# A change to a kernel

A Trainium2 kernel in Tile. Each change is traced through the code before it is run; then its result is given, and at the end why.

## The inputs

From the reference program:

~~~python
D_MODEL = 1024
BATCH = 1
SEQ = 512
DEPTH = 2
WINDOWS = (128, 512, 2048)
DILATIONS = (1, 4, 16)
N_GROUPS = 3
HEADS_PER_GROUP = 8
HEAD_DIM = 128
N_ATTN_HEADS = N_GROUPS * HEADS_PER_GROUP
ATTN_OUT_WIDTH = HEADS_PER_GROUP * HEAD_DIM
QKV_WIDTH = N_GROUPS * 3 * HEADS_PER_GROUP * HEAD_DIM
NUM_BUCKETS = 32
MAX_DISTANCE = 2048
LRU_WIDTH = D_MODEL
LRU_BLOCKS = 4
LRU_BLOCK_WIDTH = LRU_WIDTH // LRU_BLOCKS
LRU_CONV_WIDTH = 4
LRU_C = 8.0
D_FF = 3 * D_MODEL
FFN_CONV_WIDTH = 3
RMS_EPS = 1e-6
NEG_INF = -1e30
N_ATTN_LAYERS = (DEPTH + 1) // 2
N_LRU_LAYERS = DEPTH // 2
kernel_name = "hybrid_dilated_attn_rglru_convffn"
_drawn_inputs = setup_inputs
def setup_inputs(seed: int = 0) -> dict:
    key = jax.random.key(seed)
    ks = jax.random.split(key, 32)
    f32 = jnp.float32
    nrm = lambda k, shape, s: jax.random.normal(k, shape, f32) * s
    gain = lambda k: 1.0 + 0.05 * jax.random.normal(k, (DEPTH, D_MODEL), f32)
    a_target = jax.random.uniform(ks[20], (N_LRU_LAYERS, LRU_WIDTH), f32, 0.9, 0.999)
    p = a_target ** (1.0 / LRU_C)
    lam = jnp.log(p) - jnp.log1p(-p)
    return {
        "x": nrm(ks[0], (BATCH, SEQ, D_MODEL), 1.0),
        "norm_mix_pre": gain(ks[1]),
        "norm_mix_post": gain(ks[2]),
        "norm_ffn_pre": gain(ks[3]),
        "norm_ffn_post": gain(ks[4]),
        "rel_bias": nrm(ks[5], (NUM_BUCKETS, N_ATTN_HEADS), 0.5),
        "attn_w_qkv": nrm(ks[6], (N_ATTN_LAYERS, D_MODEL, QKV_WIDTH), D_MODEL ** -0.5),
        "attn_w_o": nrm(ks[7], (N_ATTN_LAYERS, ATTN_OUT_WIDTH, D_MODEL), ATTN_OUT_WIDTH ** -0.5),
        "lru_w_in": nrm(ks[8], (N_LRU_LAYERS, D_MODEL, 2 * LRU_WIDTH), D_MODEL ** -0.5),
        "lru_conv_w": nrm(ks[9], (N_LRU_LAYERS, LRU_CONV_WIDTH, LRU_WIDTH), LRU_CONV_WIDTH ** -0.5),
        "lru_conv_b": nrm(ks[10], (N_LRU_LAYERS, LRU_WIDTH), 0.02),
        "lru_ga_w": nrm(ks[11], (N_LRU_LAYERS, LRU_BLOCKS, LRU_BLOCK_WIDTH, LRU_BLOCK_WIDTH), LRU_BLOCK_WIDTH ** -0.5),
        "lru_ga_b": nrm(ks[12], (N_LRU_LAYERS, LRU_BLOCKS, LRU_BLOCK_WIDTH), 0.02),
        "lru_gx_w": nrm(ks[13], (N_LRU_LAYERS, LRU_BLOCKS, LRU_BLOCK_WIDTH, LRU_BLOCK_WIDTH), LRU_BLOCK_WIDTH ** -0.5),
        "lru_gx_b": nrm(ks[14], (N_LRU_LAYERS, LRU_BLOCKS, LRU_BLOCK_WIDTH), 0.02),
        "lru_lambda": lam,
        "lru_w_out": nrm(ks[15], (N_LRU_LAYERS, LRU_WIDTH, D_MODEL), LRU_WIDTH ** -0.5),
        "ffn_w_up": nrm(ks[16], (DEPTH, D_MODEL, 2 * D_FF), D_MODEL ** -0.5),
        "ffn_conv_w": nrm(ks[17], (DEPTH, FFN_CONV_WIDTH, 2 * D_FF), FFN_CONV_WIDTH ** -0.5),
        "ffn_conv_b": nrm(ks[18], (DEPTH, 2 * D_FF), 0.02),
        "ffn_w_down": nrm(ks[19], (DEPTH, D_FF, D_MODEL), D_FF ** -0.5),
    }
def setup_inputs(seed=0):
    import zlib
    import numpy as np
    out = dict(_drawn_inputs(seed))
    spreads = {}
    factors = {'lru_ga_b': 28.589, 'lru_gx_b': 8.0}
    for name, (base, spread) in spreads.items():
        noise = np.random.default_rng([zlib.crc32(name.encode()), seed]).standard_normal(out[name].shape)
        drawn = base * np.exp(spread * noise) if base else spread * noise
        out[name] = __import__('jax').numpy.asarray(drawn.astype(out[name].dtype))
    for name, factor in factors.items():
        out[name] = (out[name] * factor).astype(out[name].dtype)
    return out
~~~

## The kernel

This version passes the check below. Parts that the changes do not touch are left out, as marked.

~~~python
import math
from contextlib import ExitStack
import numpy as np
import concourse.bass as bass
import concourse.tile as tile
from concourse import mybir
from concourse.masks import make_identity
from concourse._compat import with_exitstack
F32 = mybir.dt.float32
F32R = mybir.dt.float32r
I32 = mybir.dt.int32
AF = mybir.ActivationFunctionType
ALU = mybir.AluOpType
AX = mybir.AxisListType
P = 128
S = 512
D = 1024
KD = D // P
HEADS = 8
HD = 128
D_FF = 3 * D
EPS = 1e-6
NEG = -1e30
BUCKETS = 32
MAX_DISTANCE = 2048
SCALE = HD**-0.5
TOE = 384
W_UNITS = 8
RAW_BUFS = 2
SLOTS = {"gate": 1, "pair": 2}
ADDED = ("first", "sum", "first1", "sum1", "mix")
PIECES = {"first": 0, "first1": 0, "gate": 1}
GEN_BUFS = 29
TOE_BUFS = 3
CP_PAD = 8
WARM = 14
PAIRS = [([0, 1], False), ([2, 3], True), ([4, 5], True), ([6, 7], False), ([8, 9], False), ([10, 11], False)]
DOWN_FROM = 6
DOWN_UNITS = 2
DOWN_AT = (3, 5, 6, 7, 8, 9, 12, 13, 15, 16, 17, 18, 19, 22)
WIDE_STEPS = (1, 3, 1, 2)
TOKEN_PACE = (1, 1, 1, 1, 1, 1, 1, 1)
SHORT_ORDER = [
    ([0, 1], [0, 1, 2]), ([0], [3]), ([2, 3], [0]), ([1], [3]), ([2, 3], [1]), ([2], [2, 3]), ([3], [2, 3]),
]
LAST_ORDER = [
    ([0, 1], [0, 1, 2]), ([2], [0]), ([0], [3]), ([1], [3]), ([3], [0]), ([2, 3], [1]), ([2], [2, 3]), ([3], [2, 3]),
]
VALUE_STEPS = [("l", 1, 1), ("l", 2, 0), ("l", 2, 1), ("l", 3, 0), ("l", 3, 1), ("s", 0, 0)]
VALUE_STEPS += [("s", 0, 2), ("s", 0, 3), ("s", 1, 0), ("s", 1, 1), ("s", 1, 2), ("s", 1, 3)]
def _bucket(dist):
    max_exact = BUCKETS // 2
    d = np.maximum(dist, 1).astype(np.float64)
    large = max_exact + (
        np.log(d / max_exact) / np.log(MAX_DISTANCE / max_exact) * (BUCKETS - max_exact)
    ).astype(np.int32)
    large = np.minimum(large, BUCKETS - 1)
    return np.where(dist < max_exact, dist, large).astype(np.int32)
# ... lines 59 to 107 left out
):
    nc = tc.nc
    ctx.enter_context(tc.manual_schedule())
    cp = ctx.enter_context(tc.tile_pool(name="cp", bufs=1))
    twice = cp.tile([P, CP_PAD], F32, tag="pad", name="pad")
    htp = ctx.enter_context(tc.tile_pool(name="htp", bufs=1))
    wp = ctx.enter_context(tc.tile_pool(name="wp", bufs=W_UNITS))
    gp = ctx.enter_context(tc.tile_pool(name="gp", bufs=GEN_BUFS))
    sp = ctx.enter_context(tc.tile_pool(name="sp", bufs=8))
    pp = ctx.enter_context(tc.tile_pool(name="pp", bufs=8, space=bass.MemoryType.PSUM))
    dp = ctx.enter_context(tc.tile_pool(name="dp", bufs=1, space=bass.MemoryType.DRAM))
    uid = [0]
    def nm(s):
        uid[0] += 1
        return f"{s}{uid[0]}"
    def gen(dt=F32, s="g"):
        return gp.tile([P, 512], dt, tag="g", name=nm(s))
    def psum(s="ps"):
        return pp.tile([P, 512], F32, tag="ps", name=nm(s))
    def small(cols, s="s"):
        return sp.tile([P, cols], F32, tag=f"s{cols}", name=nm(s))
    mm = nc.tensor.matmul
    ident = cp.tile([P, P], F32, tag="ident", name="ident")
    make_identity(nc, ident)
    xs_sb = []
    def load_x(t, cuts=1, src=None):
        xt = htp.tile([P, D], F32, tag="x", name=nm("x"), bufs=8)
        n = D // cuts
        for i in range(cuts):
            c = slice(i * n, (i + 1) * n)
            nc.sync.dma_start(xt[:, c], (x[0, t * P : (t + 1) * P, :] if src is None else src)[:, c])
        return xt
    def gains(*srcs, eng=nc.gpsimd):
        g = cp.tile([P, 2, D], F32, tag="gain", name=nm("gain"))
        for i, (src, layer) in enumerate(srcs):
            row = src[layer]
            eng.dma_start(g[:, i, :], bass.AP(tensor=row.tensor, offset=row.offset, ap=[[0, P], [1, D]]))
        return [g[:, i, :] for i in range(2)]
    def split(hi, lo, raw):
        nc.scalar.activation(hi, raw, AF.Copy)
        nc.vector.tensor_tensor(lo, raw, hi.bitcast(F32), op=ALU.subtract)
    plan, splits = [], []
    state = {"raw": 0, "free": RAW_BUFS, "at": 0, "live": 0, "next": 0, "rows": False, "hold": False, "slots": 4}
    raws, units, late = {}, {}, []
    sides, first_tiles = [], []
    total = {"open": True, "tile": None, "cols": 0, "next": 0}
    finished, after, todo = set(), {}, {}
    def add(kind, kd, cols, srcs, behind=None, own=True):
        n = len(plan)
        plan.append((kind, kd, cols, srcs))
        todo[n] = 0
        if kind in ADDED:
            after[n] = behind
        if own:
            for j in range(PIECES.get(kind, 2)):
                split_next(n, j)
        return n
    def split_next(i, j):
        splits.append((i, j))
        todo[i] += 1
# ... lines 168 to 170 left out
        if kind in ("halves", "last"):
# ... lines 172 to 178 left out
        if kind in SLOTS:
# ... lines 180 to 184 left out
    def pump(limit=2, now=False):
        for _ in range(limit):
            i, j = splits[state["at"]] if state["at"] < len(splits) else (None, 0)
            if i in raws and state["live"] < W_UNITS:
# ... lines 189 to 192 left out
                hi, lo = (
                    wp.tile([P] + list(raw.shape[1:]), F32R, tag=t, name=nm("w" + t)) for t in ("hi", "lo")
# ... lines 195 to 211 left out
    def low_parts():
        for i, j, lo, raw, hi in late:
            nc.vector.tensor_tensor(lo, raw, hi.bitcast(F32), op=ALU.subtract)
            done_reading(i, j)
        late.clear()
    def done_reading(i, j):
        finished.add((i, j))
        todo[i] -= 1
        if todo[i]:
            return
        kind = plan[i][0]
        if kind in SLOTS:
            state["slots"] += SLOTS[kind]
        elif kind not in ADDED:
            state["free"] += 1
# ... lines 227 to 243 left out
    def add_up(i):
        kind, kd, cols, srcs = plan[i]
        if total["tile"] is None or total["cols"] != cols:
            total["cols"] = cols
            total["tile"] = cp.tile([P, 512 // cols, 4, cols], F32, tag="gain", name=nm("sum"))
# ... lines 249 to 259 left out
    def load():
        i = state["raw"]
        kind, kd, cols, srcs = plan[i]
        if kind in SLOTS:
            n = SLOTS[kind]
            raw = [htp.tile([P, kd // n, cols], F32, tag="x", name=nm("raw"), bufs=8) for _ in range(n)]
            state["slots"] -= n
        else:
            raw = wp.tile([P, kd, cols], F32, tag="raw", name=nm("raw"), bufs=RAW_BUFS)
# ... lines 269 to 286 left out
    def chunk():
        i = state["next"]
        state["next"] += 1
        return i
    def take(i, j):
        while (i, j) not in units:
            before = state["live"]
            pump(1, True)
            if before == state["live"]:
                low_parts()
                loads()
                pump(1, True)
            assert before != state["live"], (i, j, plan[i][0], state, splits[state["at"]], total["open"])
        if any((i, j) == key[:2] for key in late):
            low_parts()
        return units[i, j]
    def done(n=1):
        state["live"] -= n
    def side(steps, delay=1, late=False):
        sides.append([delay, steps, late])
    def tick():
        run_sides(False)
        if not state["hold"]:
            pump(1 if state["live"] >= W_UNITS - 2 else 2)
        if state["rows"]:
            low_parts()
            loads()
        run_sides(True)
    def run_sides(late):
        for s in list(sides):
            if s[2] != late:
                continue
            s[0] -= 1
            if s[0] <= 0:
                try:
                    s[0] = next(s[1])
                except StopIteration:
                    sides.remove(s)
    def drain():
        while sides:
            tick()
    def corner_of(w, i, c0):
        return w[i * 512 : i * 512 + 512, c0 : c0 + 256].rearrange("(k p) c -> p k c", p=P)
    def w_cols(w, c0, kind="feat", own=True):
        return add(kind, KD, 256, [(w[:, c0 : c0 + 256].rearrange("(k p) c -> p k c", p=P), KD)], own=own)
    def w_value(w, *cuts):
        for i in range(2):
            w_quarter("value", w, i, cuts)
    def w_quarter(kind, w, i, cuts, behind=None):
        rows = w[i * 512 : (i + 1) * 512, :]
        srcs = [(rows[:, c0 : c0 + n].rearrange("(k p) c -> p k c", p=P), n) for c0, n in cuts]
        return add(kind, 4, 512, srcs, behind)
    def w_rows(w, r0, kind="rows"):
        add(kind, 2, D, [(w[r0 : r0 + 256, :].rearrange("(k p) c -> p k c", p=P), 2)])
# ... lines 341 to 355 left out
        before.update(mix=(mix, 0), sum=(more, 0))
    PASSES = [(0, 0), (0, 1), (1, 0)]
    def mm3(dst, l, r, start, stop):
        for n, (a, b) in enumerate(PASSES):
            mm(dst, l[a], r[b], start=start and n == 0, stop=stop and n == 2)
    def rms(parts, before=None, after=None):
        ss, b, v, y, q = small(2), small(1), small(1), small(1), small(1)
        for i, h in enumerate(parts):
# ... lines 364 to 377 left out
    def root_table():
        one = small(1)
        nc.scalar.activation(one, ident[:, 0:1], AF.Sqrt)
    def halves(ap):
        return [ap[:, 0:512], ap[:, 512:1024]]
    def new_hT():
        return tuple(htp.tile([P, KD, S], F32R, tag=f"hT{i}", name=nm(f"hT{i}")) for i in range(2))
    def prenorm(t, hT, g, wait):
        xh, gh = halves(xs_sb[t]), halves(g)
        xs = [gen(s="xs") for _ in range(2)]
        def gained(i):
            nc.vector.tensor_tensor(xs[i], xh[i], gh[i], op=ALU.mult)
        y, q = rms(xh, lambda: gained(0), lambda: gained(1))
        for i in range(2):
            nc.vector.tensor_scalar(xs[i], xs[i], y, q, op0=ALU.mult, op1=ALU.mult)
        yield wait
        transposed(t, xs, hT)
    def transposed(t, xs, hT, parts=(0, 1)):
        for i in parts:
            ps = psum("tr")
            for k in range(4):
                nc.tensor.transpose(ps[:, k * P : (k + 1) * P], xs[i][:, k * P : (k + 1) * P], ident)
            ps3 = ps.rearrange("p (k c) -> p k c", k=4)
            hi = hT[0][:, 4 * i : 4 * i + 4, t * P : (t + 1) * P]
            lo = hT[1][:, 4 * i : 4 * i + 4, t * P : (t + 1) * P]
            nc.scalar.activation(hi, ps3, AF.Copy)
            nc.vector.tensor_tensor(lo, ps3, hi.bitcast(F32), op=ALU.subtract)
    def first_norm(tiles, g):
        n = len(tiles)
        ss, b, v, y, q = (small(2)[:, :n] for _ in range(5))
# ... lines 408 to 435 left out
        yield xs
    def postnorm(t, banks, g, final):
        xh, gh = halves(xs_sb[t]), halves(g)
        u = [gen(s="post") for _ in range(2)]
        def gained(i):
            nc.vector.tensor_tensor(u[i], banks[i], gh[i], op=ALU.mult)
        y, q = rms(banks, lambda: gained(0), lambda: gained(1))
        nc.vector.tensor_tensor(y, y, q, op=ALU.mult)
        for i in range(2):
            nc.vector.scalar_tensor_tensor(xh[i], u[i], y, xh[i], op0=ALU.mult, op1=ALU.add)
            if final:
                nc.sync.dma_start(out[0, t * P : (t + 1) * P, i * 512 : (i + 1) * 512], xh[i])
    def norms(t, banks, post_g, pre_g, hT, spill, extra):
        state["hold"] = t >= 2
        if extra:
# ... lines 451 to 461 left out
    def feat(W, hT, dst, n0, n1):
        for k in range(KD):
            mm3(
                dst[:, n0:n1],
                [w[:, k, :] for w in W],
                [h[:, k, n0:n1] for h in hT],
                k == 0,
                k == KD - 1,
            )
    def corner(hT, i, j):
        return lambda a: hT[a][:, 4 * i : 4 * i + 4, j * 256 : (j + 1) * 256]
    def token_sums(hT):
# ... lines 474 to 480 left out
        def make(pace):
            pace = iter(pace)
            prior, rest = None, []
            for name in (3, 2, 4, 1):
                hi, lo = (htp.tile([P, 4, 256], F32R, tag="x", name=nm("T"), bufs=8) for _ in range(2))
                made[name] = hi, lo
                parts = [(corner(hT, *ij)(x).bitcast(F32), sg) for ij, sg in terms_of[name] for x in range(2)]
                if name in (3, 1):
                    first = parts.pop(0)[0]
                    prior = [first[:, 2 * h : 2 * h + 2] for h in range(2)]
                r = [gen(s="run").rearrange("p (k c) -> p k c", k=2) for _ in range(2)]
                for h in range(2):
                    k = slice(2 * h, 2 * h + 2)
                    a = prior[h]
                    for b, sg in parts:
                        nc.vector.tensor_tensor(r[h], a, b[:, k], op=ALU.add if sg > 0 else ALU.subtract)
                        a = r[h]
                    nc.scalar.activation(hi[:, k], r[h], AF.Copy)
                    for f in rest:
                        f()
                    rest = [
                        lambda k=k, a=a, hi=hi, lo=lo: nc.vector.tensor_tensor(
                            lo[:, k], a, hi[:, k].bitcast(F32), op=ALU.subtract
                        )
                    ]
                    yield next(pace)
                prior = r
            rest[0]()
        return (lambda name: lambda a: made[name][a]), make
    def product(banks, act):
        i = chunk()
        while plan[i][0] == "first":
            i = chunk()
        for j in range(2):
            W = take(i, j)
            for u in range(2):
                for k in range(2):
                    for n, (a, b) in enumerate(PASSES):
                        mm(
                            banks[u],
                            act(a)[:, 2 * j + k, u * P : (u + 1) * P],
                            W[b][:, k, :],
                            start=(j, k, n) == (0, 0, 0),
                            stop=(j, k, n) == (1, 1, 2),
                        )
            done()
    def two(s="vq"):
        return [psum(s) for _ in range(2)]
    def each(dst, a, b, op):
        for u in range(2):
            nc.vector.tensor_tensor(dst[u], a[u], b[u], op=op)
    def feat_tiles(n, hT, sink, halves=False, between=None, at=None):
        if halves:
            ids = [chunk() for _ in range(n)]
            W = {}
            banks = [psum() for _ in range(2 * n)]
            for hf in range(2):
                for j in range(2 * n):
                    if not hf:
                        W[j] = take(ids[j // 2], j % 2)
                    feat(W[j], hT, banks[j], hf * 256, hf * 256 + 256)
                    if hf:
                        done()
                        sink(j, banks[j])
                    tick()
            return
        for c in range(n):
            i = chunk() if at is None else at
            for m in range(2):
                ps = psum()
                feat(take(i, m), hT, ps, 0, S)
                done()
                sink(2 * c + m, ps)
                tick()
                if between:
                    between()
    def rows_proj(nchunks, act, order, post, pre, spill=None, extra=None, begin=None):
        A = {}
        seq = []
        for _, cs in order:
            seq += [k for c in cs for k in (2 * c, 2 * c + 1) if k not in seq]
        def prep(n):
            for k in seq[:n]:
                a = None if k in A else act(k)
                if a:
                    A[k] = a
        def run():
            return rows_run(nchunks, A, prep, seq, order, post, pre, spill, extra, begin)
        return prep, run
    def rows_run(nchunks, A, prep, seq, order, post, pre, spill, extra, begin):
        total.update(open=False, tile=None)
        post_g, pre_g = gains(*[g for g in (post, pre) if g is not None])
        if begin:
            begin()
        hT = new_hT() if pre is not None else None
        W, banks = {}, {}
# ... lines 577 to 580 left out
        for tiles, chunks in order:
# ... lines 582 to 615 left out
    def act_split(srcs):
        def f(k):
            if isinstance(srcs, dict) and k not in srcs:
                return None
            hi, lo = gen(F32R, "ahi"), gen(F32R, "alo")
            split(hi, lo, srcs[k])
            return hi, lo
        return f
    def column_rows(parts):
        n = sum(c for _, c in parts)
        st = gen(s="st")
        at = 0
        for src, c in parts:
            nc.sync.dma_start(st[at : at + c, :P], src)
            at += c
        return st, n
    def columns(st, n):
        ps = psum("cols")
        nc.tensor.transpose(ps[:, :n], st[:n, :P], ident[:n, :n])
        res = cp.tile([P, n], F32, tag=f"cols{n}", name=nm("cols"), bufs=4 if n == 96 else 1)
        nc.vector.tensor_copy(res, ps[:, :n])
        return res
    ffn_cols, lru_cols = {}, []
    def feature_rows():
        v = lambda r: r.rearrange("(j p) -> j p", p=P)
        v2 = lambda r: r.rearrange("n (j p) -> (n j) p", p=P)
        yield column_rows(
            [(v(lru_conv_w[0, k]), 8) for k in range(4)]
            + [(v(lru_conv_b[0]), 8), (v2(lru_ga_b[0]), 8), (v2(lru_gx_b[0]), 8), (v(lru_lambda[0]), 8)]
        )
        for layer in range(2):
            cw, cb = ffn_conv_w[layer], ffn_conv_b[layer]
            yield column_rows([(v(cw[0]), 48), (v(cw[1]), 48)])
            yield column_rows([(v(cw[2]), 48), (v(cb), 48)])
    def feature_columns(rows):
# ... lines 651 to 653 left out
        c8 = cp.tile([P, 8], F32, tag="c8", name="c8")
# ... lines 655 to 673 left out
    def ffn(layer, hT, post, pre, spill):
        ca, cc = ffn_cols[layer]
        def conv(ps, j):
            u = gen(s="u")
            nc.scalar.activation(
                u, ps, AF.Identity, scale=cc[:, j : j + 1], bias=cc[:, 48 + j : 49 + j]
            )
            for d, wc in ((1, ca[:, 48 + j : 49 + j]), (2, ca[:, j : j + 1])):
                nc.vector.scalar_tensor_tensor(
                    u[:, d:], ps[:, : S - d], wc, u[:, d:], op0=ALU.mult, op1=ALU.add
                )
            return u
        gv = {}
        def gated(b, ps, k):
            u = conv(ps, k if b < 2 else 24 + k)
            if b < 2:
                nc.scalar.activation(u, u, AF.Gelu_apprx_tanh)
            if k in gv:
                nc.vector.tensor_tensor(gv[k], gv[k], u, op=ALU.mult)
            else:
                gv[k] = u
        state["slots"] -= 4
        total_of, make = token_sums(hT)
        def sevenths(j, n):
            outs = {}
            def product(piece, act, *then):
                W = take(*piece)
                q = psum("vq")
                for n in range(2):
                    for k in range(4):
                        mm3(
                            q[:, n * 256 : (n + 1) * 256],
                            [w[:, k, n * P : (n + 1) * P] for w in W],
                            [act(a)[:, k, :] for a in range(2)],
                            k == 0,
                            k == 3,
                        )
                done()
                return q
            def out(p, s, a, q, op):
                if p not in outs:
                    outs[p] = [gen(s="w") for _ in range(2)]
                for n in range(2):
                    c = slice(n * 256, (n + 1) * 256)
                    nc.vector.tensor_tensor(outs[p][n][:, s * 256 : (s + 1) * 256], a[:, c], q[:, c], op=op)
# ... lines 719 to 743 left out
            def ends():
                for p in range(2):
                    for n in range(2):
                        gated(0, outs[p][n], 2 * (j + p) + n)
                        yield 2
            side(ends())
        def operands(base):
            def piece(i, j):
                return [gv[base + 4 * i + k][:, j * 256 : (j + 1) * 256] for k in range(4)]
            def slot(dt=F32R):
                return htp.tile([P, 4, 256], dt, tag="x", name=nm("A"), bufs=8)
# ... lines 755 to 783 left out
        def begin_operand(ops):
            op = next(ops, None)
            if op:
                next(op)
                waiting.append(op)
        def end_operand():
            if waiting:
                ready.append(next(waiting.pop(0)))
        def write():
            for dst, src in written:
                nc.sync.dma_start(dst, src)
            written.clear()
        def down_units():
            ops = (op for n in range(DOWN_UNITS) for op in operands(8 * n))
            for _ in range(2):
                begin_operand(ops)
                end_operand()
                yield
            for n in range(DOWN_UNITS):
                yield from down_unit(n, ops)
            write()
        def down_unit(unit, ops):
            c, y = [gen(s="c") for _ in range(2)], [gen(s="y") for _ in range(2)]
            def step(combine):
                op = ready.pop(0)
                q = two()
                product(q, lambda a: op[a])
                begin_operand(ops)
                write()
                combine(q)
                end_operand()
            def out(p, s, tiles):
                for u in range(2):
                    t = 2 * s + u
                    if unit < DOWN_UNITS - 1:
                        written.append((downs[unit][place(t, p)], tiles[u]))
                    else:
                        parts[t, p] = tiles[u]
            def p1(q):
                for u in range(2):
                    nc.scalar.activation(c[u], q[u], AF.Copy)
            def p2(q):
                each(y, c, q, ALU.add)
            def p3(q):
                o = [gen(s="o") for _ in range(2)]
                each(o, c, q, ALU.add)
                out(0, 0, o)
            def p4(q):
                each(y, q, y, ALU.subtract)
                each(c, q, c, ALU.subtract)
            def p5(q):
                o = [gen(s="o") for _ in range(2)]
                each(o, y, q, ALU.subtract)
                out(1, 0, o)
            def p6(q):
                each(c, q, c, ALU.subtract)
            def p7(q):
                each(y, y, q, ALU.add)
                each(c, c, q, ALU.subtract)
                out(1, 1, y)
                out(0, 1, c)
# ... lines 845 to 847 left out
        downs = [dp.tile([S, D], F32, name=nm("down")) for _ in range(DOWN_UNITS - 1)]
        parts = {}
        def place(t, p):
            return slice(t * P, (t + 1) * P), slice(p * 512, (p + 1) * 512)
        def gather():
            for t in range(4):
                for p in range(2):
                    for d in downs:
                        nc.gpsimd.dma_start(parts[t, p], d[place(t, p)], accum_op=ALU.add)
        def extra(t):
            return [parts[t, p] for p in range(2)]
# ... lines 859 to 884 left out
                def sink(b, ps):
                    gated(2 if wide else b, ps, 2 * j + b % 2)
# ... lines 887 to 894 left out
    def attention(hT, post, pre, spill):
        e_sb = gen(s="e")
        back = cp.tile([P, P], F32, tag="back", name="back")
        res2 = cp.tile([P, 8], F32, tag="res", name="res")
        res, block = res2[:, 0:4], res2[:, 4:8]
        rowv = [dp.tile([8, TOE], F32, name=f"rowv{g}") for g in range(3)]
        skew = [dp.tile([8, P, TOE], F32, name=f"skew{g}") for g in range(3)]
        def biases():
            rb = cp.tile([BUCKETS + 1, 24], F32, tag="rb", name="rb")
# ... lines 904 to 925 left out
            yield 1
            yield from feature_columns(rows)
        tables = [(0, h, 256) for h in range(HEADS)]
        tables += [(g, h, P) for h in range(6) for g in (1, 2)] + [(g, h, P) for g in (1, 2) for h in (6, 7)]
        asked = []
        def toeplitz(*which):
            while tables and len(asked) < TOE_BUFS:
                g, h, n = tables.pop(0)
                T = gp.tile([P, 256], F32, tag="toe", name=nm("toe"), bufs=TOE_BUFS)
                o = skew[g].offset + h * P * TOE + 127
                src = bass.AP(tensor=skew[g].tensor, offset=o, ap=[[TOE - 1, P], [1, n]])
                nc.gpsimd.dma_start(T[:, :n], src)
                asked.append(((g, h), T))
            key, T = asked.pop(0)
            assert key == which
            return T
        vrows = {}
        st0 = cp.tile([P, 4, 2, 8], F32, tag="st0", name="st0")
        o0 = []
        def qk(ps, scale, permute):
            o = gen(s="qk")
            dst = o.rearrange("p (r u) -> p r u", r=4) if permute else o
            src = ps.rearrange("p (u r) -> p r u", r=4) if permute else ps
            if scale is not None:
                nc.scalar.activation(dst, src, AF.Copy, scale=scale)
            else:
                nc.vector.tensor_copy(dst, src)
            return o
        def values(vs):
            ids = [chunk(), chunk()]
            banks = {}
            begin = first_tiles[0] if first_tiles else None
            for t in range(4):
                if begin and t < 2:
                    begin(t)
                banks[t] = psum("v")
                for u in range(4):
                    W = take(ids[u // 2], u % 2)
                    steps = [(k, a, b) for k in (2 * u, 2 * u + 1) for a, b in PASSES]
                    if begin and t == 0:
                        steps.sort(key=lambda s: PASSES.index(s[1:]))
                    for k, a, b in steps:
                        mm(
                            banks[t],
                            hT[a][:, k, t * P : (t + 1) * P],
                            W[b][:, k % 2, :],
                            start=(k, a, b) == (0, 0, 0),
                            stop=(k, a, b) == (KD - 1, 1, 0),
                        )
                    if t == 3 and u % 2:
                        done(2)
                if begin and t == 0:
                    continue
                if begin and t == 1:
                    begin(2)
                for u in (0, 1) if begin and t == 1 else (t,):
                    o = gen(s="v")
                    nc.scalar.activation(o, banks[u], AF.Copy)
                    vs.append(o)
                tick()
        def value_steps(p0):
            vds = [dp.tile([S, 512], F32, name=f"vrows{p0 + i}") for i in range(2)]
            vrows.update({p0: vds[0], p0 + 1: vds[1]})
            def out(p, s, tiles):
                for u in range(2):
                    t = 2 * s + u
                    nc.sync.dma_start(vds[p][t * P : (t + 1) * P, :], tiles[u])
            def steps():
                q = two()
                c = [gen(s="c") for _ in range(2)]
                product(q, corner(hT, 0, 0))
                for u in range(2):
                    nc.scalar.activation(c[u], q[u], AF.Copy)
                q = two()
                product(q, corner(hT, 1, 0))
                o = [gen(s="v") for _ in range(2)]
                each(o, c, q, ALU.add)
                out(0, 0, o)
                yield
                q = two()
                y = [gen(s="y") for _ in range(2)]
                product(q, total_of(3))
                each(y, c, q, ALU.add)
                yield
                q = two()
                product(q, total_of(2))
                each(y, q, y, ALU.subtract)
                each(c, q, c, ALU.subtract)
                yield
                q = two()
                product(q, corner(hT, 1, 1))
                each(c, q, c, ALU.subtract)
                yield
                q = two()
                product(q, total_of(4))
                o = [gen(s="v") for _ in range(2)]
                each(o, y, q, ALU.subtract)
                out(1, 0, o)
                yield
                q = two()
                product(q, total_of(1))
                each(y, y, q, ALU.add)
                each(c, c, q, ALU.subtract)
                out(1, 1, y)
                out(0, 1, c)
                yield
            return steps()
        def by_residue(vd, vs):
            for r in range(4):
                o = gen(s="vp")
                nc.sync.dma_start(o, vd.rearrange("(u r) c -> r u c", r=4)[r])
                vs.append(o)
        def qk_sink(q, k, permute):
            def f(b, ps):
                (q if b % 4 < 2 else k).append(qk(ps, SCALE if b % 4 < 2 else None, permute))
            return f
        def vtile(vs, t, part):
            return vs[t][:, part * P : (part + 1) * P]
        def scores(dst, ps, bias, mx):
            nc.vector.tensor_tensor_reduce(
                dst, ps, bias, scale=1.0, scalar=3 * NEG, op0=ALU.add, op1=ALU.max, accum_out=mx
            )
        def local(h, hh, q, k, v):
            T = toeplitz(0, h)
            L = [gen(s="L") for _ in range(2)]
            Sp = [psum("S") for _ in range(2)]
            mx = small(4)
            for a in range(4):
                o = (a % 2) * 256
                lo, k0 = (P, 0) if a == 0 else (0, (a - 1) * P)
                mm(Sp[a // 2][:, o + lo : o + 256], q[hh][:, a * P : (a + 1) * P], k[hh][:, k0 : (a + 1) * P],
                   start=True, stop=True)
            for a in range(4):
                o = (a % 2) * 256
# ... lines 1060 to 1072 left out
            for c in range(2):
                grp = blocks[4 * c : 4 * c + 4]
                ps = psum("PT")
                for n, (a, j) in enumerate(grp):
                    o = (a % 2) * 256 + j * P
                    nc.tensor.transpose(ps[:, n * P : (n + 1) * P], L[a // 2][:, o : o + P], ident)
                pt = gen(s="PT")
                if c:
                    nc.scalar.activation(pt[:, : len(grp) * P], ps[:, : len(grp) * P], AF.Copy)
                else:
                    nc.vector.tensor_copy(pt, ps)
                for n, b in enumerate(grp):
                    pts[b] = pt[:, n * P : (n + 1) * P]
            yield 1
            po = psum("O")
            for a in range(4):
                js = [1] if a == 0 else [0, 1]
                for j in js:
                    mm(po[:, a * P : (a + 1) * P], pts[a, j], vtile(v, a - 1 + j, h % 4), start=j == js[0], stop=j == 1)
            o = gen(s="o0")
            nc.scalar.activation(o, po, AF.Copy)
            od = dp.tile([P, 512], F32, name=f"o0d{h}")
            nc.sync.dma_start(od, o)
            o0.append(od)
        def strided(h, hh, qks, v, ahead=None):
            st1 = st1_box[0]
# ... lines 1099 to 1102 left out
            def exps(L, neg, gi):
                for r in range(4):
                    c = slice(r * P, (r + 1) * P)
                    nc.scalar.activation(
                        L[:, c], L[:, c], AF.Exp, bias=neg[:, r : r + 1],
                        accum_out=s12[:, 4 * gi + r : 4 * gi + r + 1],
                    )
            for gi in range(2):
                q, k = qks[gi]
                T = toeplitz(gi + 1, h)
                ps = psum("S")
                for r in range(4):
                    c = slice(r * P, (r + 1) * P)
                    mm(ps[:, c], q[hh][:, c], k[hh][:, c], start=True, stop=True)
                L = gen(s="L")
                for r in range(4):
# ... lines 1119 to 1180 left out
            for r in range(4):
                c = slice(r * P, (r + 1) * P)
                for gi in range(2):
                    mm(po[:, c], vtile(v, r, 2 * gi + hh), pts[gi][:, c], start=gi == 0, stop=gi == 1)
            pt0 = psum("OT")
            for a in range(4):
                c = slice(a * P, (a + 1) * P)
                nc.tensor.transpose(pt0[:, c], ow[:, c], ident)
            o = gen(s="oT")
            nc.scalar.activation(o.rearrange("p (u r) -> p r u", r=4), po.rearrange("p (r u) -> p r u", r=4), AF.Copy)
            nc.vector.tensor_tensor(o, o, pt0, op=ALU.add)
            oT[h] = o
        st1_box, oT = [], {}
        def regroup():
# ... lines 1195 to 1201 left out
            yield 1
            pst = psum("st")
            for a in range(4):
                mm(pst[:, :64], e_sb[:, a * P : (a + 1) * P], sel[:, a * 64 : (a + 1) * 64], start=a == 0, stop=a == 3)
            st1 = cp.tile([P, 2, 8, 4], F32, tag="st1", name="st1")
            nc.vector.tensor_copy(st1.rearrange("p s h r -> p (s h r)"), pst[:, :64])
            st1_box.append(st1)
        total_of, make = token_sums(hT)
        build = biases()
        next(build)
        def one(g):
            yield next(g)
        def value_all():
            side(make([1] * 8), late=True)
            yield
            yield from value_steps(0)
            yield from value_steps(2)
        steps = value_all()
        def step(*at):
            if at in VALUE_STEPS:
                next(steps, None)
                tick()
        for hp in range(4):
            q, k = [], []
            if hp % 2 == 0:
                v = []
                values(v)
            if hp == 0:
                first_tiles.clear()
                side(build)
            if hp == 1:
                next(steps)
            sink = qk_sink(q, k, False)
            for j in range(2):
                feat_tiles(1, hT, lambda m, ps: sink(2 * j + m, ps))
                step("l", hp, j)
            for hh in range(2):
                side(local(2 * hp + hh, hh, q, k, v), 1 + hh)
        side(regroup(), 4)
        prep, run = rows_proj(4, act_split(oT), LAST_ORDER, post, pre, spill)
        for hp in range(4):
            qs, ks, v = [], [], []
            last = hp == 3
            sink = qk_sink(qs, ks, True)
            heads = []
            for j in range(4):
                if j == 3:
                    by_residue(vrows[hp], v)
                if j == 1 and last:
                    prep(2)
                if j == 2 and last:
                    both = [(qs[:2], ks[:2])]
                    heads = [strided(6 + hh, hh, both, v, True) for hh in range(2)]
                    for hh, g in enumerate(heads):
                        side(one(g), 1 + hh)
                feat_tiles(1, hT, lambda m, ps: sink(2 * j + m, ps))
                step("s", hp, j)
            if last:
                both.append((qs[2:], ks[2:]))
                for hh, g in enumerate(heads):
                    next(g)
                    side(g, 1 + hh)
                prep(4)
                for t in range(4):
                    xs_sb[t] = load_x(t)
            else:
                both = [(qs[2 * g : 2 * g + 2], ks[2 * g : 2 * g + 2]) for g in range(2)]
                for hh in range(2):
                    side(strided(2 * hp + hh, hh, both, v), 1 + hh)
        return run()
    def lru(hT, post, pre, spill):
        cl, c8 = lru_cols
        xb, xs = [], []
        def conv(ps, j):
            u = gen(s="xb")
            nc.scalar.activation(u, ps, AF.Identity, scale=cl[:, 24 + j : 25 + j], bias=cl[:, 32 + j : 33 + j])
            for d in (1, 2, 3):
                wc = cl[:, (3 - d) * 8 + j : (3 - d) * 8 + j + 1]
                nc.vector.scalar_tensor_tensor(
                    u[:, d:], ps[:, : S - d], wc, u[:, d:], op0=ALU.mult, op1=ALU.add
                )
            hi, lo = gen(F32R, "xhi"), gen(F32R, "xlo")
            split(hi, lo, u)
            xb.append(u)
            xs.append((hi, lo))
        hs, rs, gb = [], {}, []
        def gates(n):
            W = take(chunk(), 0)
# ... lines 1290 to 1307 left out
        def decay(ns):
# ... lines 1309 to 1324 left out
            for j in js:
                a, th, _ = at[j]
                nc.vector.tensor_tensor(th, th, xb[j], op=ALU.mult)
                nc.vector.tensor_tensor_scan(th, a, th, 0.0, op0=ALU.mult, op1=ALU.add)
                hs.append(th)
                gate(j)
        def gate(j):
            if j < len(hs) and j < len(gb):
                nc.vector.tensor_tensor(hs[j], hs[j], gb[j], op=ALU.mult)
        def gate_out(j2):
            def f(m, ps):
                u = gen(s="gb")
                nc.scalar.activation(u, ps, AF.Gelu_apprx_tanh)
                gb.append(u)
                gate(len(gb) - 1)
            feat_tiles(1, hT, f)
        feat_tiles(2, hT, lambda j, ps: conv(ps, j), True)
        feat_tiles(1, hT, lambda m, ps: conv(ps, 4 + m))
        gates(0)
        feat_tiles(1, hT, lambda m, ps: conv(ps, 6 + m))
        for n in (1, 2, 3):
            gates(n)
# ... lines 1347 to 1350 left out
        prep(4)
        decay((2, 3))
        gate_out(2)
        gate_out(3)
        return run()
    qkv, w_in = attn_w_qkv[0], lru_w_in[0]
    def quarters(p0):
        def q(kind, i, f):
            return kind, qkv, i, [(g * 3 * D + 2 * D + (p0 + f) * 256, 256) for g in (1, 2)]
        return [
            [q("value", 0, 0), q("value", 1, 0)],
            [q("first", 0, 0), q("sum", 0, 1)],
            [q("sum", 1, 1)],
            [q("sum", 1, 0)],
            [q("value", 1, 1)],
            [q("first", 0, 1), q("sum", 1, 1)],
        ]
    parts = iter(quarters(0) + quarters(2))
    finished.add(None)
    chain = [None]
    def value_part(*at):
        if at in VALUE_STEPS:
            for q in next(parts):
                n = w_quarter(*q, behind=chain[-1])
                if q[0] == "sum":
                    chain.append((n, 1))
    def down_quarters(layer, ends):
        for n in range(DOWN_UNITS):
            w = ffn_w_down[layer][n * D : (n + 1) * D, :]
            def q(kind, i, f, behind=None):
                return w_quarter(kind, w, i, [(f * 512, 512)], behind)
            q("value", 0, 0)
            yield
            q("first", 0, 0, ends["sum"])
            one = q("sum", 0, 1)
            yield
            q("value", 1, 0)
            yield
            more = q("sum", 1, 1, (one, 1))
            yield
            q("value", 1, 1)
            yield
            all_ = q("sum", 1, 0, (more, 1))
            yield
            q("first", 0, 1, (all_, 1))
            ends["sum"] = (q("sum", 1, 1), 1)
            yield
    for hp in range(4):
        if hp % 2 == 0:
            w_value(qkv, (2 * D + hp * 256, 512))
        for j in range(2):
            w_cols(qkv, j * D + hp * 256)
            value_part("l", hp, j)
    for hp in range(4):
        for c, (g, j) in enumerate(((1, 0), (1, 1), (2, 0), (2, 1))):
            w_cols(qkv, g * 3 * D + j * D + hp * 256)
            value_part("s", hp, c)
    for c in range(4):
        w_rows(attn_w_o[0], c * 256)
    for layer in range(2):
# ... lines 1411 to 1421 left out
        for js, wide in PAIRS:
            if not wide:
                for j in js:
                    for c0 in (0, D_FF):
                        n = w_cols(w_up, c0 + j * 256, own=False)
                        for m in range(2):
                            split_next(n, m)
# ... lines 1429 to 1437 left out
    def warm_up():
        one, ps = gen(F32R, "one"), psum("warm")
        nc.vector.memset(one.bitcast(F32), 1.0)
        for _ in range(WARM):
            mm(ps, one[:, :P], one, start=True, stop=True)
    hT = new_hT()
# ... lines 1444 to 1472 left out
    spills = [[dp.tile([P, D], F32, name=f"xd{i}{t}") for t in range(4)] for i in range(2)]
    hT = attention(hT, (norm_mix_post, 0), (norm_ffn_pre, 0), spills[0])
    hT = ffn(0, hT, (norm_ffn_post, 0), (norm_mix_pre, 1), spills[0])
    hT = lru(hT, (norm_mix_post, 1), (norm_ffn_pre, 1), spills[1])
    ffn(1, hT, (norm_ffn_post, 1), None, spills[1])
    drain()
_INS = [
# ... lines 1480 to 1483 left out
def kernel(**inputs):
# ... lines 1485 to 1492 left out
    for name, value in [(n, inputs[n]) for n in _INS] + list(consts.items()):
        a = _np.ascontiguousarray(value)
        arrays[f"in_{name}_dram"] = a
        args.append(nc.dram_tensor(f"in_{name}_dram", a.shape, _mybir.dt.from_np(a.dtype), kind="ExternalInput").ap())
    args.append(nc.dram_tensor("out_0_dram", (1, S, D), _mybir.dt.float32, kind="ExternalOutput").ap())
# ... lines 1498 to 1502 left out
~~~

## The check

Each version is built for the chip and then run in the instruction-level simulator with its race detector on. The run must end, and the outputs must be finite and agree with the reference within bounds. A version can fail by a data race, a semaphore race, a deadlock, NaN or inf, wrong values, a read of memory that it has not written, or a refusal by the build. The simulator fills memory that was never written with NaN and refuses most reads of bytes that still belong to an earlier tile. Tile gives a tile its slot at its first write; tiles of one tag take their slots in the order in which the code first writes them, while other ready work may be reordered; a deadlock over slots is found when the kernel is built.

## Change 1, to the kernel above

~~~diff
--- before.py
+++ after.py
@@ -46,8 +46,9 @@
 LAST_ORDER = [
     ([0, 1], [0, 1, 2]), ([2], [0]), ([0], [3]), ([1], [3]), ([3], [0]), ([2, 3], [1]), ([2], [2, 3]), ([3], [2, 3]),
 ]
-VALUE_STEPS = [("l", 1, 1), ("l", 2, 0), ("l", 2, 1), ("l", 3, 0), ("l", 3, 1), ("s", 0, 0)]
-VALUE_STEPS += [("s", 0, 2), ("s", 0, 3), ("s", 1, 0), ("s", 1, 1), ("s", 1, 2), ("s", 1, 3)]
+LOCAL_STEPS = [("l", 0, 1), ("l", 1, 0), ("l", 1, 1), ("l", 2, 0), ("l", 2, 1)]
+VALUE_STEPS = LOCAL_STEPS + [("l", 3, 0), ("l", 3, 1), ("s", 0, 0), ("s", 0, 1), ("s", 0, 2), ("s", 0, 3)]
+VALUE_STEPS += [("s", 1, 0), ("s", 1, 1), ("s", 1, 2), ("s", 1, 3), ("s", 2, 0), ("s", 2, 1)]
 def _bucket(dist):
     max_exact = BUCKETS // 2
     d = np.maximum(dist, 1).astype(np.float64)
@@ -951,46 +952,45 @@
             else:
                 nc.vector.tensor_copy(dst, src)
             return o
-        def values(vs):
+        def first_values():
             ids = [chunk(), chunk()]
-            banks = {}
-            begin = first_tiles[0] if first_tiles else None
-            for t in range(4):
-                if begin and t < 2:
-                    begin(t)
-                banks[t] = psum("v")
+            begin = first_tiles.pop()
+            q = [two("v"), two("v")]
+            for t in range(2):
+                begin(t)
                 for u in range(4):
                     W = take(ids[u // 2], u % 2)
                     steps = [(k, a, b) for k in (2 * u, 2 * u + 1) for a, b in PASSES]
-                    if begin and t == 0:
+                    if t == 0:
                         steps.sort(key=lambda s: PASSES.index(s[1:]))
                     for k, a, b in steps:
                         mm(
-                            banks[t],
+                            q[k // 4][t],
                             hT[a][:, k, t * P : (t + 1) * P],
                             W[b][:, k % 2, :],
-                            start=(k, a, b) == (0, 0, 0),
-                            stop=(k, a, b) == (KD - 1, 1, 0),
+                            start=(k % 4, a, b) == (0, 0, 0),
+                            stop=(k % 4, a, b) == (3, 1, 0),
                         )
-                    if t == 3 and u % 2:
+                    if t and u % 2:
                         done(2)
-                if begin and t == 0:
-                    continue
-                if begin and t == 1:
-                    begin(2)
-                for u in (0, 1) if begin and t == 1 else (t,):
-                    o = gen(s="v")
-                    nc.scalar.activation(o, banks[u], AF.Copy)
-                    vs.append(o)
-                tick()
-        def value_steps(p0):
+            begin(2)
+            c = [gen(s="c") for _ in range(2)]
+            for u in range(2):
+                nc.scalar.activation(c[u], q[0][u], AF.Copy)
+            o = [gen(s="v") for _ in range(2)]
+            each(o, c, q[1], ALU.add)
+            tick()
+            return c, o
+        def to_rows(p0):
             vds = [dp.tile([S, 512], F32, name=f"vrows{p0 + i}") for i in range(2)]
             vrows.update({p0: vds[0], p0 + 1: vds[1]})
             def out(p, s, tiles):
                 for u in range(2):
                     t = 2 * s + u
                     nc.sync.dma_start(vds[p][t * P : (t + 1) * P, :], tiles[u])
-            def steps():
+            return out
+        def value_steps(out, c=None):
+            if not c:
                 q = two()
                 c = [gen(s="c") for _ in range(2)]
                 product(q, corner(hT, 0, 0))
@@ -1002,34 +1002,33 @@
                 each(o, c, q, ALU.add)
                 out(0, 0, o)
                 yield
-                q = two()
-                y = [gen(s="y") for _ in range(2)]
-                product(q, total_of(3))
-                each(y, c, q, ALU.add)
-                yield
-                q = two()
-                product(q, total_of(2))
-                each(y, q, y, ALU.subtract)
-                each(c, q, c, ALU.subtract)
-                yield
-                q = two()
-                product(q, corner(hT, 1, 1))
-                each(c, q, c, ALU.subtract)
-                yield
-                q = two()
-                product(q, total_of(4))
-                o = [gen(s="v") for _ in range(2)]
-                each(o, y, q, ALU.subtract)
-                out(1, 0, o)
-                yield
-                q = two()
-                product(q, total_of(1))
-                each(y, y, q, ALU.add)
-                each(c, c, q, ALU.subtract)
-                out(1, 1, y)
-                out(0, 1, c)
-                yield
-            return steps()
+            q = two()
+            y = [gen(s="y") for _ in range(2)]
+            product(q, total_of(3))
+            each(y, c, q, ALU.add)
+            yield
+            q = two()
+            product(q, total_of(2))
+            each(y, q, y, ALU.subtract)
+            each(c, q, c, ALU.subtract)
+            yield
+            q = two()
+            product(q, corner(hT, 1, 1))
+            each(c, q, c, ALU.subtract)
+            yield
+            q = two()
+            product(q, total_of(4))
+            o = [gen(s="v") for _ in range(2)]
+            each(o, y, q, ALU.subtract)
+            out(1, 0, o)
+            yield
+            q = two()
+            product(q, total_of(1))
+            each(y, y, q, ALU.add)
+            each(c, c, q, ALU.subtract)
+            out(1, 1, y)
+            out(0, 1, c)
+            yield
         def by_residue(vd, vs):
             for r in range(4):
                 o = gen(s="vp")
@@ -1084,6 +1083,8 @@
                 for n, b in enumerate(grp):
                     pts[b] = pt[:, n * P : (n + 1) * P]
             yield 1
+            while len(v) < 4:
+                yield 1
             po = psum("O")
             for a in range(4):
                 js = [1] if a == 0 else [0, 1]
@@ -1211,26 +1212,29 @@
         next(build)
         def one(g):
             yield next(g)
-        def value_all():
-            side(make([1] * 8), late=True)
-            yield
-            yield from value_steps(0)
-            yield from value_steps(2)
-        steps = value_all()
+        local_v = [[], []]
+        def to_local(p, s, tiles):
+            local_v[p].extend(tiles)
+        def value_all(c):
+            yield from value_steps(to_local, c)
+            yield from value_steps(to_rows(0))
+            yield from value_steps(to_rows(2))
         def step(*at):
             if at in VALUE_STEPS:
                 next(steps, None)
                 tick()
         for hp in range(4):
             q, k = [], []
-            if hp % 2 == 0:
-                v = []
-                values(v)
             if hp == 0:
-                first_tiles.clear()
+                c, o = first_values()
+                to_local(0, 0, o)
+                steps = value_all(c)
+                sums = make([1] * 8)
+                next(sums)
+                next(sums)
+                side(sums, late=True)
                 side(build)
-            if hp == 1:
-                next(steps)
+            v = local_v[hp // 2]
             sink = qk_sink(q, k, False)
             for j in range(2):
                 feat_tiles(1, hT, lambda m, ps: sink(2 * j + m, ps))
@@ -1245,7 +1249,7 @@
             sink = qk_sink(qs, ks, True)
             heads = []
             for j in range(4):
-                if j == 3:
+                if j == 3 and hp:
                     by_residue(vrows[hp], v)
                 if j == 1 and last:
                     prep(2)
@@ -1256,6 +1260,8 @@
                         side(one(g), 1 + hh)
                 feat_tiles(1, hT, lambda m, ps: sink(2 * j + m, ps))
                 step("s", hp, j)
+            if not hp:
+                by_residue(vrows[hp], v)
             if last:
                 both.append((qs[2:], ks[2:]))
                 for hh, g in enumerate(heads):
@@ -1354,18 +1360,20 @@
         gate_out(3)
         return run()
     qkv, w_in = attn_w_qkv[0], lru_w_in[0]
-    def quarters(p0):
+    def quarters(cuts, begun=False):
         def q(kind, i, f):
-            return kind, qkv, i, [(g * 3 * D + 2 * D + (p0 + f) * 256, 256) for g in (1, 2)]
-        return [
-            [q("value", 0, 0), q("value", 1, 0)],
+            return kind, qkv, i, cuts(f)
+        return [[q("value", 0, 0), q("value", 1, 0)]] * (not begun) + [
             [q("first", 0, 0), q("sum", 0, 1)],
             [q("sum", 1, 1)],
             [q("sum", 1, 0)],
             [q("value", 1, 1)],
             [q("first", 0, 1), q("sum", 1, 1)],
         ]
-    parts = iter(quarters(0) + quarters(2))
+    def strided_cuts(p0):
+        return lambda f: [(g * 3 * D + 2 * D + (p0 + f) * 256, 256) for g in (1, 2)]
+    parts = quarters(lambda f: [(2 * D + f * 512, 512)], True)
+    parts = iter(parts + quarters(strided_cuts(0)) + quarters(strided_cuts(2)))
     finished.add(None)
     chain = [None]
     def value_part(*at):
@@ -1396,8 +1404,8 @@
             ends["sum"] = (q("sum", 1, 1), 1)
             yield
     for hp in range(4):
-        if hp % 2 == 0:
-            w_value(qkv, (2 * D + hp * 256, 512))
+        if hp == 0:
+            w_value(qkv, (2 * D, 512))
         for j in range(2):
             w_cols(qkv, j * D + hp * 256)
             value_part("l", hp, j)
~~~

### Trace

1. The hunks in order.
- The constants: `VALUE_STEPS` becomes five local entries, then six, then six.
- `values` becomes `first_values`: four PSUM tiles of tag `ps`, two token tiles, and `c` and `o` from tag `g`.
- `value_steps` takes `out` and `c`; `to_rows` makes the DRAM tiles.
- `local` gains `while len(v) < 4: yield 1`.
- The driver: `local_v`, `to_local`, `value_all(c)`, an early `make`.
- `by_residue` for `hp` 0 moves behind its inner loop.
- `quarters` takes `cuts` and `begun`; only one `w_value` remains in the plan.

2. Do producer and consumer counts agree? `VALUE_STEPS` has 5 + 6 + 6 = 17 entries. `quarters(..., True)` multiplies the first list by `not begun` = 0, leaving 5 parts; each strided call gives 6; the total is 17. With `c` given, `value_steps` skips the block with the first yield and yields 5 times; each of the others yields 6. All three are 17.

3. Does `chunk()` meet the plan in order? The plan begins value, value, cols l00, cols l01, then `first`, `sum` of ("l",0,1), cols l10, `sum`, cols l11, `sum`. The code takes two ids in `first_values`, then l00 and l01 by `feat_tiles`, then `step("l",0,1)`, where `product` skips `first` and takes `sum`. The next trip takes l10, then the next sum. In the middle, ("l",3,0) adds value, value and runs `corner(hT, 0, 0)` and `corner(hT, 1, 0)`. At the end ("s",2,1) adds `first`, `sum`, and `total_of(1)` takes the sum. The orders agree.

4. Is the algebra still right? `q[0][t]` sums k 0..3 and `q[1][t]` k 4..7 for tokens 0..255, which are the products of corners (0,0) and (1,0) with the two value quarters. So `c` is the first product and `o` the top left output, as in the unskipped branch. The local cuts `(2 * D + f * 512, 512)` put heads 0..3 at f = 0 and 4..7 at f = 1, matching `local_v[hp // 2]` and `vtile(v, ..., h % 4)`.

5. PSUM flags. For t = 0 the steps of u = 0 are sorted by pass, so (0,0,0) is first and starts bank `q[0][0]`; u = 2 begins with (4,0,0), which starts `q[1][0]`. The last steps of u = 1 and u = 3 are (3,1,0) and (7,1,0), which stop. For t = 1 the order is k first, with the same ends. The Trainium skill's PSUM page wants the first matmul of a group to clear the written bits of its bank; each group has a whole tile, hence a bank, of its own. `each(o, c, q[1], ALU.add)` has one PSUM input, since `c` was copied to SBUF, so the two-PSUM-input trap does not apply.

6. Units. Four are taken; `if t and u % 2: done(2)` fires at t = 1 for u = 1 and u = 3, which returns four. Nothing is returned in t = 0, where they are needed again. The balance is exact.

7. Are the sums written before `total_of(3)` reads them? `make` writes two halves per name. Two `next(sums)` calls emit both `hi` halves of name 3 and the first `lo`; the second `lo` sits in `rest`. The side starts with delay 1, and two `feat_tiles` give four ticks, so six halves are made before `step("l",0,1)`, including that `lo`. Name 2 is needed one step later and is complete except where the next half flushes it, and that is the fifth `next`. Name 4 finishes at the tick of `step("l",0,1)`, and name 1 within l10. `pace` has 8 entries for 8 yields.

8. Is `hT` whole when `next(sums)` reads tokens 256..511? The old loop called `begin(2)` and nothing later, then read t = 2 and t = 3, so `begin(2)` supplies both, at once or through ticks. The old code had one tick before t = 2 and two before t = 3; the new code has one tick. The body of `begin` (in `start`) is left out, so whether the last tile needs a second tick cannot be closed here. `first_tiles.pop()` replaces reading entry 0 and clearing; with one entry they agree.

9. Order of `local_v`. `to_local(0, 0, o)` puts t 0, 1 in list 0; `out(1, 0, o)` puts t 0, 1 in list 1; the last step gives `out(1, 1, y)` and `out(0, 1, c)`, tiles 2 and 3 of each. Both lists reach four at ("l",2,1). The lists are extended in place, so waiting generators see the growth. `y` and `c` are not written after that: the next `value_steps` makes its own.

10. Could the waiting locals end in a deadlock over tag `g`? Heads 0..3 wait with two `pt` tiles each, 8 tiles. At ("l",2,1) there are also 8 value tiles, `e_sb`, and 4 q/k tiles: 21 of 29, with the run tiles already dead. The tick in that same `step` resumes all four and frees the pts. No PSUM tile is held over the wait, because `po` is made after it. In `hp` 1, five `st` tiles might remain: 5 + 1 + 6 values + 8 q/k + about 6 L and pt is 26. Lines of `local` and `biases` are left out, so this is approximate.

11. Strided phase: is `vrows[0]` complete when read? Its six steps end at ("s",0,3), and `if not hp: by_residue(...)` follows the loop and precedes the `strided` sides. `vrows[1]` was written by the same step and is read in `hp` 1. `vrows[2]` and `vrows[3]` end at ("s",2,1), before j = 3 of `hp` 2. At ("s",2,1) two `oT` tiles, four `v`, `c` and `y`, and a few L and q/k tiles are live, about 20.

12. Tag `x` has 8 buffers: four names times hi and lo fill all of them. The initial x tiles must be dead by the third name; their reads precede `sums`, given step 8. The later `load_x` comes after ("s",3,3), past the last `total_of` at ("s",2,1).

13. The `gain` tag has one buffer, shared by the first norm's gains and the `total` tile in `add_up`. The first `first` entry is now at plan index 4. With `after` None in `finished`, could it load before `begin(2)` reads the gains? `take` pumps only until its key exists, so only four pieces are split by then, with l00 and l01 in the two raw buffers. Whether `loads` passes on to an added kind then is left out, so a cycle there is possible but not shown.

14. The chain: `chain[-1]` carries from the local sums to the strided ones, so the total tile is restarted only behind the last local sum. A single 512 cut with `sum` is also the form that `down_quarters` uses.

15. Weighing: counts, orders and flags close on printed lines. The riskiest new access is the early read of `hT` by `sums`, preceded by `begin(2)` and a tick; next is the early total tile in `gain`. Neither is shown to fail, so the forecast is that the version passes.

Verdict before the run: it passes the check (chance of passing: 66 in 100).

### Result

The version passed the check.

## Why change 1 passed

A near version read memory that it had not written, or went out of bounds:

~~~text
RuntimeError: Attempt to read data for sbuf tensor T92_415 (id: 88) accessed memory that's uninitialized
~~~

From that version to this one:

~~~diff
--- before.py
+++ after.py
@@ -47,6 +47,6 @@
     ([0, 1], [0, 1, 2]), ([2], [0]), ([0], [3]), ([1], [3]), ([3], [0]), ([2, 3], [1]), ([2], [2, 3]), ([3], [2, 3]),
 ]
-LOCAL_STEPS = [("l", 0, 0), ("l", 0, 1), ("l", 1, 0), ("l", 1, 1), ("l", 2, 0)]
-VALUE_STEPS = LOCAL_STEPS + [("l", 2, 1), ("l", 3, 0), ("l", 3, 1), ("s", 0, 0), ("s", 0, 1), ("s", 0, 2)]
+LOCAL_STEPS = [("l", 0, 1), ("l", 1, 0), ("l", 1, 1), ("l", 2, 0), ("l", 2, 1)]
+VALUE_STEPS = LOCAL_STEPS + [("l", 3, 0), ("l", 3, 1), ("s", 0, 0), ("s", 0, 1), ("s", 0, 2), ("s", 0, 3)]
 VALUE_STEPS += [("s", 1, 0), ("s", 1, 1), ("s", 1, 2), ("s", 1, 3), ("s", 2, 0), ("s", 2, 1)]
 def _bucket(dist):
@@ -1230,5 +1230,8 @@
                 to_local(0, 0, o)
                 steps = value_all(c)
-                side(make([1] * 8), late=True)
+                sums = make([1] * 8)
+                next(sums)
+                next(sums)
+                side(sums, late=True)
                 side(build)
             v = local_v[hp // 2]
~~~

The place that could most easily break is `product(q, total_of(3))`, the first sum product. `make` writes each `lo` half late: it sits in `rest` and is emitted only by the following `next`. So both halves of name 3 need three calls.

In the near version the first step was `("l", 0, 0)` and `side(make([1] * 8), late=True)` started with nothing emitted. One `feat_tiles` gives two ticks, and `step` calls `next(steps, None)` before its own `tick()`. Two calls had written both `hi` halves and the first `lo`. The product also reads `act(a)[:, 2 * j + k, ...]` for j = 1 and a = 1, which is the second `lo` half. Its write came later in the code, so no dependency could put it first. The message names a `T` tile, the name given in `make`; likely that `lo`.

Here the first step is `("l", 0, 1)`, with two direct `next(sums)` calls and four ticks: six calls against three needed. Name 2 needs five calls and has nine before its product at `("l", 1, 0)`: those six, the tick in the first `step` and two more in `feat_tiles`. By the printed counts either edit alone would suffice for these reads (not run): four calls each way at the first product. The deciding rule comes from the code's order; the message confirms the unwritten read.

On a chip. No chip run of this version is shown, and a pass in the simulator leaves that open.

The trace in hindsight. The forecast was right. Step 7 decided it: it counted the deferred `lo` in `rest`, the two early calls and the four ticks. Recounted, that gives six halves before the first product, name 2 closed by the fifth `next`, and name 1 closed by the ninth within l10.



The pass settles for this build the doubts of step 8 (whether `begin(2)` and one tick leave `hT` whole) and step 13 (a cycle over `gain`). Those two rested on left-out lines of `start` and `loads`; steps 10 and 11 estimated live tiles past left-out lines of `local`, `biases` and `strided`.

To carry over. When a consumer step is moved earlier against a generator that defers its last write to the next call, count the calls made before each read, and require one more than the number of pieces made up to and including the last one read.
